# A change to a kernel

A Trainium2 kernel in Tile. Each change is traced through the code before it is run; then its result is given, and at the end why.

## The inputs

From the reference program:

~~~python
D_MODEL = 1024
BATCH = 1
SEQ = 512
DEPTH = 2
DEC_BATCH = 1
DEC_SEQ = 256
PAST_LEN = 128
D_MIX = D_MODEL
N_GROUPS = 4
W_GROUP = D_MIX // N_GROUPS
H_A = 4
NOPE_A = 64
ROPE_A = 32
V_A = W_GROUP // H_A
Q_LORA = 192
KV_LORA = 128
H_B = 4
DK_B = 32
DV_B = W_GROUP // H_B
W_C = W_GROUP
H_C = 4
BW_C = W_C // H_C
CONV_W = 4
CONV_PAD_L = CONV_W // 2
LRU_C = 8.0
H_D = 4
KV_H_D = 2
HD_D = W_GROUP // H_D
GRID_W = 64
ROPE_THETA = 500000.0
ROPE_FRAC = 4
MLA_ROPE_THETA = 10000.0
AXIAL_THETA = 10000.0
Q_BLOCK = 128
EPS = 1e-6
IN_SIZES = (Q_LORA, KV_LORA, ROPE_A, W_GROUP,
            H_B * 2 * DK_B, H_B * 2 * DK_B, H_B * DV_B, W_GROUP,
            W_C, W_GROUP,
            H_D * HD_D, KV_H_D * HD_D, KV_H_D * HD_D, W_GROUP)
N_IN = sum(IN_SIZES)
kernel_name = 'hybrid_hymba_encoder_two_groups'
~~~

The reference program's inputs, by name, type and shape:

~~~text
x_prompt: float32 [1, 512, 1024]
x_sample: float32 [1, 256, 1024]
c_prompt: float32 [1, 1024]
c_sample: float32 [1, 1024]
ada_w: float32 [2, 1024, 3072]
ada_b: float32 [2, 3072]
norm_g: float32 [2, 1024]
w_in: float32 [2, 1024, 2912]
mla_q_norm: float32 [2, 192]
mla_w_uq: float32 [2, 192, 384]
mla_kv_norm: float32 [2, 128]
mla_w_ukv: float32 [2, 128, 512]
diff_lambda: float32 [2, 4, 32]
diff_subln: float32 [2, 64]
lru_conv_w: float32 [2, 4, 256]
lru_conv_b: float32 [2, 256]
lru_wa: float32 [2, 2, 4, 64, 64]
lru_ba: float32 [2, 2, 256]
lru_wx: float32 [2, 2, 4, 64, 64]
lru_bx: float32 [2, 2, 256]
lru_lambda: float32 [2, 2, 256]
gqa_q_norm: float32 [2, 64]
gqa_k_norm: float32 [2, 64]
w_out: float32 [2, 1024, 1024]
final_norm: float32 [1024]
~~~

## The kernel

This version passes the check below. Parts that the changes do not touch are left out, as marked.

~~~python
import math
from contextlib import ExitStack
import numpy as np
import concourse.bass as bass
import concourse.tile as tile
from concourse import mybir
from concourse._compat import with_exitstack
F32 = mybir.dt.float32
F32R = mybir.dt.float32r
I32 = mybir.dt.int32
BF16 = mybir.dt.bfloat16
AF = mybir.ActivationFunctionType
ALU = mybir.AluOpType
AX = mybir.AxisListType
P = 128
D = 1024
KC = 8
T = 768
NT = 6
DEPTH = 2
EPS = 1e-6
GRP = ((0, 512), (512, 256))
GTILES = ((0, 1, 2, 3), (4, 5))
POS = (0, 1, 2, 3, 0, 1)
ROT_A = ["s", "tr", "acc"]
WO_ORD = ((1, 0), (0, 1), (1, 1))
ROT_B = ["acc", "tr"]
START = (("x", 0), ("x", 1), ("w", 0), ("w", 2), ("w", 1), ("w", 3), ("a",), ("a",), ("h", 0, 0), ("a",), ("a",), ("h", 0, 1), ("h", 1, 0), ("h", 1, 1))
ROT_C = ["s", "tr", "acc"]
GO_D, GO_A, GO_B = ((0, 1), (0, 1), (0, 1))
KORD = (6, 7, 4, 5, 0, 1, 2, 3)
F_D, F_A, F_B, F_C = ((0.897, 1.178), (0.494, 0.213), (1.2, 1.393), (1.833, 0.976))
MIX_A, MIX_B = (((3,), (3,)), ((0, 2, 1), (2, 0, 1)))
SPL = ((3, 0), (0, 0), (2, 0), None, (3, 1), (0, 1), (2, 1))
LATE = (3, 4)
LAG_D, LAG_A, LAG_B = ((1, 1), (1, 1), (1, 2))
FINE_D, FINE_A, FINE_B = ((1, 1), (1, 1), (0, 1))
DUE_D, DUE_A, DUE_B = ((0, 0), (0, -3), (0, 2))
PRE_D, PRE_A, PRE_B, UP_AT = ((0, 0), (0, 0), (0, 0), (5, 5))
EN_C, EN_N, EN_ML = ("gv", "va", "vvvg")
KQ, KN, EN_K = ((0, 0), (1, 1), "v")
EN_Z, EN_ZK = ("a", "v")
EN_Q = "v"
EN_X, EN_Y = ("v", "vvg")
EN_L = "g"
EN_E, EN_V = ("aav", "a")
ADA_T = ("wh", "wl") * 4
EN_T, EN_F, EN_W, EN_A = ("gvv", "gggv", "ggv", "gv")
EN_P, EN_D, EN_M = ("va", "vv", "va")
TCH = (("qd", 256), ("kdvd", 288), ("vb", 256), ("qb", 256), ("kb", 256), ("a", 320))
OFF = {}
_o = 0
for _n, _s in (("qa", 192), ("kva", 128), ("kra", 32), ("ga", 256), ("qb", 256), ("kb", 256),
               ("vb", 256), ("gb", 256), ("xc", 256), ("gc", 256), ("qd", 256), ("kd", 128),
               ("vd", 128), ("gd", 256)):
    OFF[_n] = (_o, _s)
    _o += _s
PR_NG, PR_SH, PR_SC, PR_CW, PR_CB, PR_BA, PR_BX, PR_LAM, PR_QN, PR_KN, PR_N = (
    0, 8, 16, 24, 32, 34, 38, 42, 46, 48, 49)
BR_GQ, BR_DL, BR_SUB, BR_N = 0, 256, 384, 448
@with_exitstack
def body(ctx, tc, I, O, dbg=None):
    nc = tc.nc
    dbg = dbg or {}
    pool = ctx.enter_context(tc.tile_pool(name="sb", bufs=1))
    ppool = ctx.enter_context(tc.tile_pool(name="ps", bufs=2, space=bass.MemoryType.PSUM))
    dpool = ctx.enter_context(tc.tile_pool(name="dr", bufs=1, space=bass.MemoryType.DRAM))
    BUFS = {"ws": 4, "wh": 6, "wl": 6, "b": 47, "p": 6, "pt": 6, "rot": 2, "tmp": 2, "t1": 4}
    cnt = [0]
    def sb(shape, dt=F32, tag=None, bufs=None):
        cnt[0] += 1
        nm = f"{tag or 'c'}_{cnt[0]}"
        tag = tag or nm
        return pool.tile(list(shape), dt, name=nm, tag=tag, bufs=bufs or BUFS.get(tag, 1))
    PBUFS = {"acc": 2, "s": 2, "tr": 3, "pv": 1}
    rot_acc = ["acc"]
    def ps(tag):
        cnt[0] += 1
        if tag == "acc":
            rot_acc.append(rot_acc.pop(0))
            tag = rot_acc[-1]
        return ppool.tile([P, 512], F32, name=f"{tag}_{cnt[0]}", tag=tag, bufs=PBUFS[tag])
    def gt(g, box, dt=F32R):
        if g == 0:
            return sb([P, 512], dt, tag="b")
        if not box:
            t = sb([P, 2, 256], dt, tag="b")
            box.extend([t[:, 1], t[:, 0]])
        return box.pop()
    def pair(g):
        box = []
        return gt(g, box), gt(g, box)
    def act(out, in_, f=AF.Copy, **kw):
        return nc.scalar.activation(out, in_, f, **kw)
    V = nc.vector
    G = nc.gpsimd
    xn0 = {}
    def first_load(tiles):
        for tt in tiles:
            x = sb([P, D], tag="p")
            nc.sync.dma_start(x, I["x"][tt * P:(tt + 1) * P, :])
            xn0[tt] = x[:, :512], x[:, 512:]
    first_load(GTILES[0])
    cT = sb([P, KC, 2])
    nc.sync.dma_start(cT, I["cT"])
    ct_ = sb([P, KC, 2])
    act(ct_, cT, AF.Tanh, scale=0.5)
    V.scalar_tensor_tensor(ct_, ct_, 1.0, cT, op0=ALU.add, op1=ALU.mult)
    cs = sb([P, KC, 32])
    G.memset(cs, 0.0)
    V.tensor_scalar(cs[:, :, 0:2], ct_, 0.5, None, op0=ALU.mult)
    sum4 = sb([P, 2])
    nc.sync.dma_start(sum4, I["sum4"])
    PRA = sb([P, DEPTH, PR_N])
    nc.sync.dma_start(PRA, I["PR"])
    ident = sb([P, P])
    nc.sync.dma_start(ident, I["ident"])
    c8 = sb([P, 2, 4, 8])
    c32 = sb([P, 2, 4, 32])
    bones = sb([P, 2])
    Z = sb([P, 512])
    G.memset(Z, 0.0)
    xd = dpool.tile([T, D], F32, name="xd", tag="xd")
    gd = dpool.tile([2 * DEPTH, D], F32, name="gd", tag="gd")
    def rsqrt(v, n, tag="rs_y", bufs=3):
        sh = sb([P, n], I32, tag="rs_s", bufs=3)
        V.tensor_single_scalar(sh, v.bitcast(I32), 1, op=ALU.logical_shift_right)
        y = sb([P, n], tag=tag, bufs=bufs)
        V.tensor_scalar(y.bitcast(I32), sh, -1.0, float(0x5F3759DF), op0=ALU.mult, op1=ALU.add)
        t = sb([P, n], tag="rs_t", bufs=3)
        for _ in range(3):
            V.scalar_tensor_tensor(t, y, -0.5, y, op0=ALU.mult, op1=ALU.mult)
            V.tensor_tensor(t, t, v, op=ALU.mult)
            V.scalar_tensor_tensor(y, t, 1.5, y, op0=ALU.add, op1=ALU.mult)
        return y
    A0, A1, A2 = 2 ** (-13 / 27), 2 ** (-4 / 9), 2 ** (-1 / 3)
    def rsqrt_neg(u):
        sh = sb([P, 1], I32, tag="rs_s", bufs=3)
        V.tensor_single_scalar(sh, u.bitcast(I32), 1, op=ALU.logical_shift_right)
        y = sb([P, 1], tag="rs_y", bufs=3)
        V.tensor_scalar(y.bitcast(I32), sh, -1.0, float(0x9EF9FA39), op0=ALU.mult, op1=ALU.add)
        t = sb([P, 1], tag="rs_t", bufs=3)
        for a in (A0, A1, A2):
            V.scalar_tensor_tensor(t, y, u, y, op0=ALU.mult, op1=ALU.mult)
            V.scalar_tensor_tensor(y, t, 3 * a * a, y, op0=ALU.add, op1=ALU.mult)
        return y
    def rms(ss, n, scale, tag="rs_y", bufs=3):
        v = sb([P, n], tag="rs_v", bufs=3)
        G.tensor_scalar(v, ss, scale, EPS, op0=ALU.mult, op1=ALU.add)
        return rsqrt(v, n, tag, bufs)
    def copy(e, dst, src):
        if e == "a":
            act(dst, src)
        else:
            V.tensor_copy(dst, src)
    def scaled(e, dst, src, f):
        if e == "a":
            act(dst, src, AF.Copy, scale=f)
        else:
            (G if e == "g" else V).tensor_scalar(dst, src, f, None, op0=ALU.mult)
    turn = {}
    def engine(es):
        turn[es] = i = turn.get(es, -1) + 1
        return {"g": G, "v": V}[es[i % len(es)]]
    def split_w(w, shape, th="wh", tl="wl", eng="g"):
        hi = sb(shape, F32R, tag=th) if isinstance(th, str) else th
        act(hi, w)
        lo = sb(shape, F32R, tag=tl) if isinstance(tl, str) else tl
        engine(eng).tensor_tensor(lo, w, hi.bitcast(F32), op=ALU.subtract)
        return hi, lo
    def ada_load(l, j, k, tag):
        w = sb([P, 512], tag=tag)
        nc.sync.dma_start(w, I["ada"][l, j, :, k * 512:(k + 1) * 512])
        return w
    def ada_chunk(l, j, evac, deep):
        acc = ps("acc")
        for k in range(KC):
            w = deep[j][k] if deep else ada_load(l, j, k, ADA_T[k])
            c = 32 * (k % 4)
            nc.tensor.matmul(acc[c:c + 32], cs[:, k], w, start=(k < 4), stop=(k >= 4))
        evac(acc)
    def ada_affine(l, PR, A, B, deep=None):
        for j in (0, 2, 1, 3):
            def evac(acc):
                row = sb([P, 512], tag="tmp")
                V.tensor_copy(row, acc)
                tr = ps("tr")
                for i in range(4):
                    nc.tensor.matmul(tr[:, 2 * i:2 * i + 2], row[:, i * P:(i + 1) * P], sum4, start=True, stop=True)
                src = tr[:, :8].rearrange("p (k g) -> p k g", g=2)
                ks = slice((j % 2) * 4, (j % 2) * 4 + 4)
                if j < 2:
                    b = PR[:, PR_SH:PR_SH + 8][:, ks].unsqueeze(2).to_broadcast([P, 4, 2])
                    V.tensor_tensor(B[:, ks], src, b, op=ALU.add)
                else:
                    b = PR[:, PR_SC:PR_SC + 8][:, ks].unsqueeze(2).to_broadcast([P, 4, 2])
                    g = PR[:, PR_NG:PR_NG + 8][:, ks].unsqueeze(2).to_broadcast([P, 4, 2])
                    V.tensor_tensor(A[:, ks], src, b, op=ALU.add)
                    V.tensor_scalar(A[:, ks], A[:, ks], 1.0, None, op0=ALU.add)
                    V.tensor_tensor(A[:, ks], A[:, ks], g, op=ALU.mult)
            ada_chunk(l, j, evac, deep)
            yield
    def ada_gate(l):
        for j in range(2):
            c = slice(j * 512, (j + 1) * 512)
            def evac(acc):
                b2 = sb([2, 512], tag="t5")
                nc.sync.dma_start(b2, I["adabg"][l, :, c].to_broadcast([2, 512]))
                row = sb([P, 512], tag="tmp")
                V.tensor_copy(row, acc)
                rows = ps("acc")
                nc.tensor.matmul(rows[:2], sum4, row, start=True, stop=True)
                V.tensor_tensor(b2, rows[:2], b2, op=ALU.add)
                nc.sync.dma_start(gd[2 * l:2 * l + 2, c], b2)
            ada_chunk(l, 4 + j, evac, None)
            yield
    def load_split(src, n, kg, ncol, tl="wl", th="wh", eng="g"):
        his, los = [], []
        for q in range(n):
            w = sb([P, kg, ncol], tag="ws")
            nc.sync.dma_start(w, src(q))
            hi, lo = split_w(w, [P, kg, ncol], th, tl, eng)
            his.append(hi)
            los.append(lo)
        return his, los
    def mm3(out, sh, sl, mh, ml, first, last):
        nc.tensor.matmul(out, sh, mh, start=first, stop=False)
        nc.tensor.matmul(out, sh, ml, start=False, stop=False)
        nc.tensor.matmul(out, sl, mh, start=False, stop=last)
    def dump(name, t):
        if name in dbg:
            nc.sync.dma_start(dbg[name], t)
    def sumsq(x, ss):
        junk = sb([P, 512], BF16, tag="tmp")
        act(junk[:, :x.shape[1]], x, AF.Square, accum_out=ss)
    def norm_half(x, ss):
        sumsq(x, ss[:, 0:1])
        V.tensor_scalar(ss[:, 0:1], ss[:, 0:1], -1.0 / D, -EPS, op0=ALU.mult, op1=ALU.add)
    def norm_whole(x, ss):
        sumsq(x, ss[:, 1:2])
        V.scalar_tensor_tensor(ss[:, 1:2], ss[:, 1:2], -1.0 / D, ss[:, 0:1], op0=ALU.mult, op1=ALU.add)
        return rsqrt_neg(ss[:, 1:2])
    def modulate(g, xns, A, B, h, ks=range(KC)):
        t0, n = GRP[g]
        for k in ks:
            tr = ps("tr")
            for i, xn in enumerate(xns):
                nc.tensor.transpose(tr[:, i * P:(i + 1) * P], xn[k // 4][:, (k % 4) * P:(k % 4 + 1) * P], ident)
            f = sb([P, 512], tag="tmp")
            act(f[:, :n], tr[:, :n], AF.Identity, scale=A[:, k, g:g + 1], bias=B[:, k, g:g + 1])
            hi, lo = pair(g)
            if EN_M[k % len(EN_M)] == "a":
                act(hi, f[:, :n])
            else:
                V.tensor_copy(hi, f[:, :n])
            engine(EN_ML).tensor_tensor(lo, f[:, :n], hi.bitcast(F32), op=ALU.subtract)
            h[0][k], h[1][k] = hi, lo
    PR = PRA[:, 0]
    A, B = (sb([P, KC, 2], tag="ada" + c, bufs=2) for c in "AB")
# ... lines 260 to 273 left out
    V.tensor_tensor(s2, s, s, op=ALU.mult)
    pl = sb([P, DEPTH, 4])
    V.memset(pl, 1.0 / 17)
    for k in range(15, 0, -2):
        V.tensor_tensor(pl, pl, s2, op=ALU.mult)
        V.tensor_scalar(pl, pl, 1.0 / k, None, op0=ALU.add)
    V.tensor_tensor(pl, pl, s, op=ALU.mult)
    nm = sb([P, DEPTH, 4])
    V.tensor_scalar(nm, lam, -1.0, 0.0, op0=ALU.mult, op1=ALU.max)
    V.scalar_tensor_tensor(pl, pl, 2.0, nm, op0=ALU.mult, op1=ALU.add)
    c4s = sb([P, DEPTH, 4])
    V.tensor_scalar(c4s, pl, -4.0, None, op0=ALU.mult)
    c2s = sb([P, DEPTH, 4])
    V.tensor_scalar(c2s, pl, -2.0, None, op0=ALU.mult)
    hbs = sb([P, DEPTH, 8])
    V.tensor_scalar(hbs, PRA[:, :, PR_BA:PR_BA + 8], 0.5, None, op0=ALU.mult)
    def first_norm(tiles):
        for tt in tiles:
            x = xn0[tt]
            ss = sb([P, 2], tag="ss", bufs=NT)
            norm_half(x[0], ss)
            r = norm_whole(x[1], ss)
            for xh in x:
                scaled(EN_N[tt // 4], xh, xh, r)
    H = [([None] * KC, [None] * KC) for _ in range(2)]
    for step in START:
        if step[0] == "x":
            if step[1]:
                first_load(GTILES[1])
            first_norm(GTILES[step[1]])
        elif step[0] == "w":
            deep[step[1]] = [ada_load(0, step[1], k, "b") for k in range(KC)]
        elif step[0] == "a":
            next(ada0)
        else:
            _, g, hf = step
            modulate(g, [xn0[tt] for tt in GTILES[g]], A, B, H[g], range(4 * hf, 4 * hf + 4))
    nc.sync.dma_start(c8, I["rope8"])
    nc.sync.dma_start(c32, I["rope32"])
    nc.sync.dma_start(bones, I["bones"])
    for l in range(DEPTH):
        if l:
            PR = PRA[:, l]
        BR = sb([P, BR_N], tag="pt")
        nc.sync.dma_start(BR, I["BR"][l])
        raw = sb([P, 2, 4, 64], tag="rot")
        nc.sync.dma_start(raw, I["rope64"])
        Ct = sb([P, 4, 2, 64], tag="pt")
        St = sb([P, 4, 2, 64], tag="pt")
        for qk in range(2):
            for i, dst in enumerate((Ct, St)):
                g = BR[:, BR_GQ + 128 * qk + 64 * i:BR_GQ + 128 * qk + 64 * (i + 1)]
                engine(EN_C).tensor_tensor(dst[:, :, qk], raw[:, i], g.unsqueeze(1).to_broadcast([P, 4, 64]), op=ALU.mult)
# ... lines 327 to 342 left out
        def token_load(ci):
            ncol = TCH[ci][1]
            base = sum(c for _, c in TCH[:ci]) * KC
            return load_split(
                lambda q: I["wt"][l, :, base + q * 2 * ncol:base + (q + 1) * 2 * ncol].rearrange(
                    "p (k c) -> p k c", k=2), 4, 2, ncol, eng=EN_T)
        def token_chunk(ci, evac, loaded=None):
            ncol = TCH[ci][1]
            his, los = loaded or token_load(ci)
            for tt in range(NT):
                acc = ps("acc")
                g = 0 if tt < 4 else 1
                s = slice(tt * P - GRP[g][0], (tt + 1) * P - GRP[g][0])
                hh, hl = H[g]
# ... lines 357 to 361 left out
        def feat_load(m):
            return load_split(
                lambda q: I["wf"][l, m, :, q * 512:(q + 1) * 512].rearrange("p (k c) -> p k c", k=4), 2, 4, P, eng=EN_F)
        def feat_tile(m, evac, loaded=None):
            his, los = loaded or feat_load(m)
            for g, (t0, n) in enumerate(GRP):
                acc = ps("acc")
                hh, hl = H[g]
                for k in range(KC):
                    mm3(acc[:, :n], his[k // 4][:, k % 4], los[k // 4][:, k % 4], hh[k], hl[k], k == 0, k == KC - 1)
                evac(g, t0, n, acc)
                yield
        def split_evac(hi, lo, src, scale=None):
            if scale is None:
                act(hi, src)
                V.tensor_tensor(lo, src, hi.bitcast(F32), op=ALU.subtract)
            else:
                act(hi, src, AF.Copy, scale=scale)
                V.scalar_tensor_tensor(lo, src, scale, hi.bitcast(F32), op0=ALU.mult, op1=ALU.subtract)
        og = [[None] * KC for _ in range(2)]
        def gate_in(k, g):
            return og[g][k]
        def gates(br, ahead):
            boxes = [], []
            w = feat_load(2 + 2 * br)
            for m in range(2):
                def evac(g, t0, n, acc):
                    t = sb([P, 512], tag="tmp")
                    act(t[:, :n], acc[:, :n], AF.Tanh, scale=0.5)
                    d = gate_in(2 * br + m, g)
                    if d is None:
                        d = og[g][2 * br + m] = gt(g, boxes[g], F32)
                        V.scalar_tensor_tensor(d, t[:, :n], 1.0, acc[:, :n], op0=ALU.add, op1=ALU.mult)
                    else:
                        V.scalar_tensor_tensor(t[:, :n], t[:, :n], 1.0, acc[:, :n], op0=ALU.add, op1=ALU.mult)
                        V.tensor_tensor(d, d, t[:, :n], op=ALU.mult)
                for i, _ in enumerate(feat_tile(2 + 2 * br + m, evac, w)):
                    if i == 0 and m == 0 and ahead:
                        w = feat_load(2 + 2 * br + 1)
                    yield
                if m == 0 and not ahead:
                    w = feat_load(2 + 2 * br + 1)
        def gate_mul(br, m, g, o, f=ALU.mult):
            n = GRP[g][1]
            k = 2 * br + m
            dump(f"o{l}_{br}_{m}_{g}", o[:, :n])
            if og[g][k] is None:
                og[g][k] = o
            else:
                V.tensor_tensor(og[g][k], og[g][k], o[:, :n], op=ALU.mult)
        def softmax(scores, g, h2, den=None):
            n = GRP[g][1]
            pt = sb([P, 2, n], tag="p")
            mx = sb([P, 2], tag="mx", bufs=4)
            if den is None:
                den = sb([P, 2], tag="den", bufs=8)
            if n == 512:
                views = [ps("s"), ps("s")]
            else:
                b = ps("s")
                views = [b[:, :256], b[:, 256:]]
            for i in range(2):
                scores(views[i], h2 * 2 + i)
            if n == 512:
                for i in range(2):
                    V.tensor_reduce(mx[:, i:i + 1], views[i], axis=AX.X, op=ALU.min)
            else:
                V.tensor_reduce(mx, b.rearrange("p (a c) -> p a c", a=2), axis=AX.X, op=ALU.min)
            for i in range(2):
                act(pt[:, i], views[i], AF.Exp, bias=mx[:, i:i + 1], scale=-1.0, accum_out=den[:, i:i + 1])
            return pt, den
        def transpose_pv(Ps, g, vt, done):
            t0, n = GRP[g]
            nk = n // P
            pv = ps("pv")
            for k0 in range(0, nk, 2):
                pts = []
                for kt in (k0, k0 + 1):
                    tr = ps("tr")
                    for qt in range(nk):
                        nc.tensor.transpose(tr[:, qt * P:(qt + 1) * P],
                                            Ps[qt // 2][:, qt % 2, kt * P:(kt + 1) * P], ident)
                    pt = sb([P, 512], tag="pt")
                    copy(EN_E[kt % len(EN_E)], pt[:, :n], tr[:, :n])
                    pts.append(pt)
                for i in range(2):
                    nc.tensor.matmul(pv[64 * i:64 * i + 64, :n], vt[g][:, k0 + i], pts[i][:, :n],
                                     start=(k0 == 0), stop=(k0 + 2 == nk))
                yield
            done(pv)
        def o_evac(o, j, pv, n):
            dst = o[64 * j:64 * j + 64, :n]
            act(dst, pv[64:128, :n])
            V.tensor_tensor(dst, pv[:64, :n], dst, op=ALU.add)
        pipe, late = [], []
        def push(job):
            for e in late:
                e[0] -= 1
            while late and late[0][0] <= 0:
                late.pop(0)[1]()
            pipe.append(job)
            if job:
                job["stacks"]()
                job["age"] = 0
                yield
            for j in pipe[::-1]:
                if j is None:
                    continue
                if j is not job:
                    j["age"] += 1
                    if j["age"] == j["lag"]:
                        yield from j["soft"]()
                    elif j["age"] == j["lag"] + 1:
                        pipe.remove(j)
                        yield from j["pv"]()
        def flush():
            while any(pipe):
                for _ in push(None):
                    pass
            pipe.clear()
            while late:
                late.pop(0)[1]()
        def plain_job(stacks, scores, vt, j, g, o, after):
            n = GRP[g][1]
            st = {}
            def soft():
                st["P"] = []
                for h2 in range(n // 256):
                    pt, den = softmax(lambda out, qt: scores(out, qt, *st["qk"]), g, h2)
                    V.reciprocal(den, den)
                    for i in range(2):
                        scaled(EN_P[i], pt[:, i], pt[:, i], den[:, i:i + 1])
                    st["P"].append(pt)
                    yield
            def pv():
                yield from transpose_pv(st["P"], g, vt, lambda pv: o_evac(o, j, pv, n))
                after()
            return {"stacks": lambda: st.__setitem__("qk", stacks()), "soft": soft, "pv": pv, "w": n // 256}
        def v_tiles(nh):
            boxes = [], []
            both = [[gt(g, boxes[g], F32).rearrange("p (t d) -> p t d", d=P) for g in range(2)] for _ in range(nh // 2)]
            return both, [[both[h // 2][g][:, :, 64 * (h % 2):64 * (h % 2) + 64] for g in range(2)] for h in range(nh)]
        def v_evac(both, tt, src):
            g, i0 = (0, tt) if tt < 4 else (1, tt - 4)
            for i, vt in enumerate(both):
                copy(EN_V[i % len(EN_V)], vt[g][:, i0], src[:, P * i:P * i + P])
        def transposed(src, g, rows=P):
            tr = ps("tr")
            for i, tt in enumerate(GTILES[g]):
                nc.tensor.transpose(tr[:rows, i * P:(i + 1) * P], src(tt), ident)
            return tr
        def gqa():
            qr = sb([P, NT, 256], tag="rot")
            kr = sb([P, NT, 256], tag="rot")
            ssq = sb([P, NT, 4], tag="ssq")
            ssk = sb([P, NT, 2], tag="ssk")
            both, Vs = v_tiles(2)
            def rope64(dst, z, ss, tt, qk, nh):
                z3 = z.rearrange("p (h d) -> p h d", h=nh)
                zs = z.rearrange("p (h r d) -> p h r d", r=2, d=32)[:, :, ::-1, :]
                sq = sb([P, 256], tag="t1")
                act(sq[:, :nh * 64], z, AF.Square)
                V.tensor_reduce(ss, sq[:, :nh * 64].rearrange("p (h d) -> p h d", h=nh), axis=AX.X, op=ALU.add)
                ct = Ct[:, POS[tt], qk].unsqueeze(1).to_broadcast([P, nh, 64])
                st = St[:, POS[tt], qk].rearrange("p (r d) -> p r d", r=2).unsqueeze(1).to_broadcast([P, nh, 2, 32])
                a = sb([P, 256], tag="t1")
                V.tensor_tensor(a[:, :nh * 64].rearrange("p (h d) -> p h d", h=nh), z3, ct, op=ALU.mult)
                b = sb([P, 256], tag="t1")
                V.tensor_tensor(b[:, :nh * 64].rearrange("p (h r d) -> p h r d", r=2, d=32), zs, st, op=ALU.mult)
                V.tensor_tensor(dst, a[:, :nh * 64], b[:, :nh * 64], op=ALU.add)
            def evac_q(tt, acc):
                rope64(qr[:, tt], acc[:, :256], ssq[:, tt], tt, 0, 4)
            def evac_k(tt, acc):
                rope64(kr[:, tt, :128], acc[:, :128], ssk[:, tt], tt, 1, 2)
                v_evac(both, tt, acc[:, 128:256])
                z = acc[:, 256:288]
                a = sb([P, 32], tag="t2", bufs=2)
                V.tensor_tensor(a, z, c32[:, 0, POS[tt]], op=ALU.mult)
                b = sb([P, 32], tag="t2", bufs=2)
                V.tensor_tensor(b.rearrange("p (r d) -> p r d", r=2), z.rearrange("p (r d) -> p r d", r=2)[:, ::-1],
                                c32[:, 1, POS[tt]].rearrange("p (r d) -> p r d", r=2), op=ALU.mult)
                V.tensor_tensor(kpe[:, tt], a, b, op=ALU.add)
            def norm_q():
                rq = rms(ssq.rearrange("p a b -> p (a b)"), 24, 1.0 / 64)
                for tt in range(NT):
                    q3 = qr[:, tt].rearrange("p (h d) -> p h d", h=4)
                    V.tensor_tensor(q3, q3, rq[:, tt * 4:tt * 4 + 4].unsqueeze(2).to_broadcast([P, 4, 64]), op=ALU.mult)
            def norm_k():
                rk = rms(ssk.rearrange("p a b -> p (a b)"), 12, 1.0 / 64)
                for tt in range(NT):
                    k3 = kr[:, tt].rearrange("p (h e d) -> p h e d", h=2, e=2)
                    kn = sb([P, 128], tag="t1")
                    V.tensor_tensor(kn.rearrange("p (h d) -> p h d", h=2),
                                    kr[:, tt, :128].rearrange("p (h d) -> p h d", h=2),
                                    rk[:, tt * 2:tt * 2 + 2].unsqueeze(2).to_broadcast([P, 2, 64]), op=ALU.mult)
                    copy(EN_K, k3, kn.rearrange("p (h d) -> p h d", h=2).unsqueeze(2).to_broadcast([P, 2, 2, 64]))
            both_ways = [(0, evac_q, norm_q), (1, evac_k, norm_k)][::1 - 2 * KQ[l]]
            (c0, e0, n0), (c1, e1, n1) = both_ways
# ... lines 560 to 568 left out
            for g in GO_D:
                n = GRP[g][1]
                for p in range(2):
                    tr = transposed(lambda tt: kr[:, tt, p * P:(p + 1) * P], g)
                    kh, kl = pair(g)
                    split_evac(kh[:, :n], kl[:, :n], tr[:, :n], -64 ** -0.5)
                    tr = transposed(lambda tt: qr[:, tt, p * P:(p + 1) * P], g)
                    Q = pair(g)
                    for j, q in enumerate(Q):
                        split_evac(q[:64, :n], q[64:, :n], tr[64 * j:64 * j + 64, :n])
                    st[g, p] = kh, kl, Q
            def scores(out, qt, q, kh, kl):
                s = q[:, qt * P:(qt + 1) * P]
                nc.tensor.matmul(out, s, kh, start=True, stop=False)
                nc.tensor.matmul(out, s, kl, start=False, stop=True)
            def attn():
                for g in GO_D:
                    box = []
                    for p in range(2):
                        kh, kl, Q = st[g, p]
                        o = gt(g, box, F32)
                        for j, q in enumerate(Q):
                            yield plain_job(lambda q=q, kh=kh, kl=kl: (q, kh, kl), scores, Vs[p], j, g, o,
                                            lambda g=g, p=p, j=j, o=o: gate_mul(3, p, g, o) if j else None)
            jobs["d"] = attn
        def diff():
            both, Vs = v_tiles(4)
            def evac_v(tt, acc):
                v_evac(both, tt, acc)
            yield from token_chunk(2, evac_v)
            qr = sb([P, NT, 256], tag="rot")
            kr = sb([P, NT, 256], tag="rot")
            def mk(dst):
                def evac(tt, acc):
                    copy(EN_Q, dst[:, tt], acc[:, :256])
                    z = dst[:, tt].rearrange("p (s d) -> p s d", s=8)[:, :, 0:8]
                    zs = dst[:, tt].rearrange("p (s r d) -> p s r d", s=8, d=4)[:, :, 0:2, :][:, :, ::-1, :]
                    R = engine(EN_X)
                    a = sb([P, 8, 8], tag="t3", bufs=2)
                    R.tensor_tensor(a, z, c8[:, 0, POS[tt]].unsqueeze(1).to_broadcast([P, 8, 8]), op=ALU.mult)
                    b = sb([P, 8, 8], tag="t3", bufs=2)
                    R.tensor_tensor(b.rearrange("p s (r d) -> p s r d", r=2), zs,
                                    c8[:, 1, POS[tt]].rearrange("p (r d) -> p r d", r=2).unsqueeze(1).to_broadcast(
                                        [P, 8, 2, 4]), op=ALU.mult)
                    R.tensor_tensor(z, a, b, op=ALU.add)
# ... lines 614 to 616 left out
            def stacks(cp, s, g):
                n = GRP[g][1]
                sl = slice(32 * s, 32 * s + 32)
                q, k = pair(g)
                for i, src in enumerate((cp[0], cp[0], cp[1])):
                    nc.sync.dma_start(q[32 * i:32 * i + 32, :n].bitcast(F32), src[sl, :n].bitcast(F32))
                for i, src in enumerate((cp[2], cp[3], cp[2])):
                    nc.sync.dma_start(k[32 * i:32 * i + 32, :n].bitcast(F32), src[sl, :n].bitcast(F32))
                return q, k
            def job(g, cp, half, j, o, dens, after):
                n = GRP[g][1]
                st = {}
                def soft():
                    st["P"] = []
                    for h2 in range(n // 256):
                        (p1, d1), (p2, d2) = [softmax(
                            lambda out, qt: nc.tensor.matmul(out, q[:96, qt * P:(qt + 1) * P], k[:96], start=True,
                                                             stop=True), g, h2, d) for (q, k), d in
                            zip(st["qk"], (dens[:, 2 * h2:2 * h2 + 2, 2 * half + j], None))]
                        V.reciprocal(d2, d2)
                        V.scalar_tensor_tensor(d2, d2, nlam, d1, op0=ALU.mult, op1=ALU.mult)
                        for i in range(2):
                            V.scalar_tensor_tensor(p1[:, i], p2[:, i], d2[:, i:i + 1], p1[:, i],
                                                   op0=ALU.mult, op1=ALU.add)
                        st["P"].append(p1)
                        yield
                def pv():
                    yield from transpose_pv(st["P"], g, Vs[2 * half + j], lambda pv: o_evac(o, j, pv, n))
                    after()
                return {"stacks": lambda: st.__setitem__("qk", [stacks(cp(), 2 * j + i, g) for i in range(2)]),
                        "soft": soft, "pv": pv, "w": n // 256}
            def attn():
                for g in GO_B:
                    n = GRP[g][1]
                    box2 = []
                    os_ = [gt(g, box2, F32) for _ in range(2)]
                    dens = sb([P, n // P, 4], tag="dens", bufs=2)
                    for half in range(2):
                        box = []
                        def cp(half=half, box=box, g=g, n=n):
                            if not box:
                                for src, scale in ((qr, None), (kr, -32 ** -0.5)):
                                    tr = transposed(lambda tt: src[:, tt, half * P:(half + 1) * P], g)
                                    box.extend(pair(g))
                                    split_evac(box[-2], box[-1], tr[:, :n], scale)
                            return box
                        for j in range(2):
                            yield job(g, cp, half, j, os_[half], dens,
                                      lambda g=g, os_=os_, dens=dens, last=(half and j): post(g, os_, dens) if last else None)
            def post(g, os_, dens):
                t0, n = GRP[g]
                nt = n // P
                ss = ps("tr")
                for m in range(2):
                    sq = sb([P, 512], tag="tmp")
                    act(sq[:, :n], os_[m][:, :n], AF.Square)
                    for i in range(nt):
                        c = i * 4 + 2 * m
                        nc.tensor.matmul(ss[:, c:c + 2], sq[:, i * P:(i + 1) * P], bones, start=True, stop=True)
                v = sb([P, nt * 4], tag="s2")
                d = dens.rearrange("p t h -> p (t h)")
                V.scalar_tensor_tensor(v, d, EPS, d, op0=ALU.mult, op1=ALU.mult)
                V.scalar_tensor_tensor(v, ss[:, :nt * 4], 1.0 / 64, v, op0=ALU.mult, op1=ALU.add)
                r = rsqrt(v, nt * 4)
                late.append([LATE[l], lambda: post2(g, os_, r)])
            def post2(g, os_, r):
                t0, n = GRP[g]
                nt = n // P
                tr = ps("tr")
                for i in range(nt):
                    nc.tensor.transpose(tr[:4, i * P:(i + 1) * P], r[:, i * 4:i * 4 + 4], ident)
                act(Z[:4, :n], tr[:4, :n])
                for m in range(2):
                    gate_mul(1, m, g, os_[m])
                for m in range(2):
                    bc = ps("tr")
                    nc.tensor.matmul(bc[:, :n], subS[:, m], Z[:, :n], start=True, stop=True)
                    d = og[g][2 + m]
                    V.tensor_tensor(d[:, :n], bc[:, :n], d[:, :n], op=ALU.mult)
                posted.append(g)
            jobs["b"] = attn
        def mla(ahead):
            lat = [pair(g) + pair(g) + pair(g) for g in range(2)]
            rq = [None] * NT
            def evac(tt, acc):
                g = 0 if tt < 4 else 1
                qh, ql, (ch, cl) = lat[g][0:4:2], lat[g][1:4:2], lat[g][4:6]
                z = sb([P, 320], tag="pt")
                copy(EN_Z, z, acc[:, :320])
                ss = sb([P, 2], tag="ssa", bufs=2)
                j = sb([P, 256], tag="t1")
                act(j[:, :192], z[:, :192], AF.Square, accum_out=ss[:, 0:1])
                act(j[:, :128], z[:, 192:], AF.Square, accum_out=ss[:, 1:2])
                V.tensor_scalar(ss[:, 0:1], ss[:, 0:1], 128.0 / 192.0, None, op0=ALU.mult)
                r = rq[tt] = rms(ss, 2, 1.0 / 128, "rsq", NT + 2)
                zk = sb([P, 256], tag="t1")
                scaled(EN_ZK, zk[:, :128], z[:, 192:], r[:, 1:2])
                tr = ps("tr")
# ... lines 715 to 732 left out
            qr = [sb([P, NT, 192], tag="rot") for _ in range(2)]
            both, Vs = v_tiles(4)
            for g, tiles in enumerate(GTILES):
                qh, ql, (ch, cl) = lat[g][0:4:2], lat[g][1:4:2], lat[g][4:6]
                for ti, tt in enumerate(tiles):
# ... lines 738 to 745 left out
                    for i in range(2):
# ... lines 747 to 749 left out
                        R = engine(EN_Y)
# ... lines 751 to 759 left out
            def keys(g, p, kp):
                n = GRP[g][1]
                ch, cl = lat[g][4:6]
                acc = ps("tr")
                mm3(acc[:, :n], wkvh[0][:, 0, p * P:(p + 1) * P], wkvl[0][:, 0, p * P:(p + 1) * P], ch, cl, True, True)
                K = []
# ... lines 766 to 771 left out
                return K
            def scores(out, qt, qh, ql, kh, kl):
                s = slice(qt * P, (qt + 1) * P)
                mm3(out, qh[:96, s], ql[:96, s], kh[:96], kl[:96], True, True)
            def attn():
                for g in GO_A:
                    n = GRP[g][1]
                    kp, box = [], []
                    for p in range(2):
                        o = gt(g, box, F32)
                        K = []
                        def stacks(j, g=g, p=p, K=K, kp=kp, n=n):
                            if not kp:
                                tr = transposed(lambda tt: kpe[:, tt], g, 32)
                                kp.append(gt(g, []))
                                split_evac(kp[0][:32], kp[0][32:64], tr[:32, :n], -96 ** -0.5)
                            if not K:
                                K.extend(keys(g, p, kp[0]))
                            qh, ql = pair(g)
                            tr = transposed(lambda tt: qr[p][:, tt, j * 96:(j + 1) * 96], g, 96)
                            split_evac(qh[:96], ql[:96], tr[:96, :n])
                            return (qh, ql) + K[j]
# ... lines 794 to 800 left out
                w = sb([P, 4, P], tag="ws")
# ... lines 802 to 807 left out
                def evac(g, t0, n, acc):
                    xp = sb([P, n + 3], tag="tmp")
                    G.memset(xp[:, :2], 0.0)
                    G.memset(xp[:, 2 + n:3 + n], 0.0)
                    act(xp[:, 2:2 + n], acc[:, :n])
                    xv = xvs[g]
                    cw = PR[:, PR_CW + 4 * ct:PR_CW + 4 * ct + 4]
                    V.tensor_scalar(xv, xp[:, :n], cw[:, 0:1], PR[:, PR_CB + ct:PR_CB + ct + 1],
                                    op0=ALU.mult, op1=ALU.add)
                    for j in range(1, 4):
                        V.scalar_tensor_tensor(xv, xp[:, j:j + n], cw[:, j:j + 1], xv, op0=ALU.mult, op1=ALU.add)
# ... lines 819 to 829 left out
                            acc = ps("tr")
# ... lines 831 to 854 left out
        def split_o(br, g):
            f = 0.25 if br == 2 else 0.5
            for k in (2 * br, 2 * br + 1):
                hi, lo, o = *pair(g), og[g][k]
                act(hi, o, AF.Copy, scale=f)
                V.scalar_tensor_tensor(lo, o, f, hi.bitcast(F32), op0=ALU.mult, op1=ALU.subtract)
                O2[g][k] = hi, lo
                yield
        W = {}
        def w_half(hf, slots):
            for k, (tl, th) in zip(KORD, slots):
                w = sb([P, 512], tag="ws")
                nc.sync.dma_start(w, I["wo"][l, hf, :, k * 512:(k + 1) * 512])
                W[hf, k] = split_w(w, [P, 512], th, tl, EN_W)
                yield
# ... lines 870 to 872 left out
        def chain(*gens):
            for g in gens:
                yield from g
        def take(gen, n=10 ** 6):
            for _ in range(n):
                if next(gen, 0) == 0:
                    break
# ... lines 880 to 901 left out
        if l + 1 < DEPTH:
            A, B = (sb([P, KC, 2], tag="ada" + c, bufs=2) for c in "AB")
            ada.append(ada_affine(l + 1, PRA[:, l + 1], A, B))
        ada = chain(*ada, ada_gate(l))
        def mixed(brs, ahead):
            for br in brs:
                gen = gates(br, ahead)
                while True:
                    n = 0
                    for _ in range(2):
# ... lines 912 to 930 left out
        rot_acc[:] = ["acc"]
        xsrc = I["x"] if l == 0 else xd
        xs = [[None, None] for _ in range(NT)]
        sst = [None] * NT
        last = l + 1 == DEPTH
        Hn = [([None] * KC, [None] * KC) for _ in range(2)]
        if last:
            fn = [None, None]
        def w_out(g, hf):
            c = slice(hf * 512, (hf + 1) * 512)
            bc = sb([P, 512], tag="b")
            nc.sync.dma_start(bc, gd[2 * l + g:2 * l + g + 1, c].to_broadcast([P, 512]))
            for ti, tt in enumerate(GTILES[g]):
                if g == ga and hf == 0:
                    x = sb([P, 512], tag="b")
                else:
                    if ti % 2 == 0:
                        pair = sb([P, 2, 512], tag="p")
# ... lines 949 to 951 left out
                s = slice(ti * P, (ti + 1) * P)
                halves = last and (g, hf) == WO_ORD[-1] and tt == GTILES[g][-1]
                for p in ((slice(0, 256), slice(256, 512)) if halves else (slice(0, 512),)):
                    acc = ps("acc")
                    for k in KORD:
                        mm3(acc[:, p], O2[g][k][0][:, s], O2[g][k][1][:, s], *(w[:, p] for w in W[hf, k]),
                            k == KORD[0], k == KORD[-1])
                    t = sb([P, 512], tag="tmp")
                    V.tensor_tensor(t[:, p], acc[:, p], bc[:, p], op=ALU.mult)
                    V.tensor_tensor(x[:, p], x[:, p], t[:, p], op=ALU.add)
                    if halves and p.start == 0:
                        sumsq(x[:, p], sst[tt][:, 1:2])
                        V.scalar_tensor_tensor(sst[tt][:, 0:1], sst[tt][:, 1:2], -1.0 / D, sst[tt][:, 0:1],
# ... lines 965 to 967 left out
                if hf == 0:
                    sst[tt] = sb([P, 2], tag="ss", bufs=NT)
                    norm_half(x, sst[tt])
                    if last:
                        G.tensor_tensor(x, x, fn[0], op=ALU.mult)
                else:
                    r = norm_whole(x[:, 256:] if halves else x, sst[tt])
                    x0 = xs[tt][0]
                    act(x0, x0, AF.Copy, scale=r)
                    if last:
                        V.scalar_tensor_tensor(x, x, r, fn[1], op0=ALU.mult, op1=ALU.mult)
                        nc.sync.dma_start(O["y"][tt * P:(tt + 1) * P, :512], x0)
                        nc.sync.dma_start(O["y"][tt * P:(tt + 1) * P, c], x)
                    else:
                        act(x, x, AF.Copy, scale=r)
                yield
            if hf and not last:
                modulate(g, [xs[tt] for tt in GTILES[g]], A, B, Hn[g])
        ga, gb = GO_B
        def rest():
            while ga not in posted:
                yield
            if last:
                fnt = sb([P, D], tag="p")
                nc.sync.dma_start(fnt, I["fn"])
                fn[:] = fnt[:, :512], fnt[:, 512:]
            yield from split_o(1, ga)
            yield from w_out(ga, 0)
        w0 = w_half(0, [("wl", "wh")] * 4 + [("b", "b")] * 4)
        fill = chain(mixed(MIX_B[l], PRE_B[l]), ada, *[w0 if e is None else split_o(e[0], GO_B[e[1]]) for e in SPL], rest())
        js = list(jobs["b"]())
        weave(js[:4], fill, F_B[l], LAG_B[l], FINE_B[l], DUE_B[l])
# ... lines 1000 to 1002 left out
        take(split_o(1, gb))
        big = [sb([P, 3, 512], F32R, tag="rot") for _ in range(2)]
        take(w_half(1, [("b", "b")] * 2 + [(big[0][:, i], big[1][:, i]) for i in range(3)] + [("pt", "pt")] * 3))
        rot_acc[:] = ROT_C
        for g, hf in WO_ORD:
# ... lines 1008 to 1010 left out
        H = Hn
def _rope_tab(half, theta, pos):
    e = (np.arange(half, dtype=np.float32) / np.float32(half)).astype(np.float64)
    inv = np.power(np.float64(theta), -e).astype(np.float32)
    ang = (np.asarray(pos, np.float32)[:, None] * inv[None, :]).astype(np.float32).astype(np.float64)
    return np.cos(ang).astype(np.float32), np.sin(ang).astype(np.float32)
def _tok(a):
    return a.reshape(4, P, -1).transpose(1, 0, 2)
_PERM64 = np.concatenate([np.arange(0, 16), np.arange(32, 48), np.arange(16, 32), np.arange(48, 64)])
def _layout(inp):
    f = {k: np.asarray(v) for k, v in inp.items()}
    pos = np.arange(512)
    out = {}
    out["ident"] = np.eye(P, dtype=np.float32)
    c, s = _rope_tab(4, 500000.0, pos)
    out["rope8"] = np.stack([_tok(np.concatenate([c, c], 1)), _tok(np.concatenate([-s, s], 1))], 1)
# ... lines 1027 to 1050 left out
    PR = np.zeros((DEPTH, P, PR_N), np.float32)
# ... lines 1052 to 1059 left out
    PR[:, :96, PR_QN:PR_QN + 2] = f["mla_q_norm"].reshape(DEPTH, 2, 96).transpose(0, 2, 1)
    PR[:, :, PR_KN] = f["mla_kv_norm"]
    out["PR"] = PR.transpose(1, 0, 2)
    BR = np.zeros((DEPTH, BR_N), np.float32)
    sw = np.concatenate([np.arange(32, 64), np.arange(0, 32)])
    for i, n in enumerate(("gqa_q_norm", "gqa_k_norm")):
        g = f[n][:, _PERM64]
        BR[:, BR_GQ + 128 * i:BR_GQ + 128 * i + 64] = g
        BR[:, BR_GQ + 128 * i + 64:BR_GQ + 128 * i + 128] = g[:, sw]
    BR[:, BR_DL:BR_DL + 128] = f["diff_lambda"].reshape(DEPTH, 128)
    BR[:, BR_SUB:BR_SUB + 64] = f["diff_subln"]
    out["BR"] = np.repeat(BR[:, None], P, axis=1)
    w = f["w_in"]
    def cols(n):
        o, s = OFF[n]
        c = np.arange(o, o + s)
        if n in ("qd", "kd"):
            c = c.reshape(-1, 64)[:, _PERM64].ravel()
        return c
    tc_cols = [cols("qd"), np.concatenate([cols("kd"), cols("vd"), cols("kra")]), cols("vb"), cols("qb"), cols("kb"),
               np.concatenate([cols("qa"), cols("kva")])]
    out["wt"] = np.concatenate([w[:, :, c].reshape(DEPTH, KC, P, len(c)).transpose(0, 2, 1, 3).reshape(DEPTH, P, -1)
                                for c in tc_cols], 2)
    fc = np.concatenate([cols(n) for n in ("xc", "ga", "gb", "gc", "gd")])
    out["wf"] = w[:, :, fc].reshape(DEPTH, KC, P, 10, P).transpose(0, 3, 2, 1, 4).reshape(DEPTH, 10, P, KC * P)
    wuq = np.zeros((DEPTH, P, 2, 384), np.float32)
    wuq[:, :96] = f["mla_w_uq"].reshape(DEPTH, 2, 96, 384).transpose(0, 2, 1, 3)
    out["wuq"] = wuq
    kv = f["mla_w_ukv"].reshape(DEPTH, P, 4, 128)
    out["wukv"] = np.concatenate([kv[..., :64].reshape(DEPTH, P, 256), kv[..., 64:].reshape(DEPTH, P, 256)], 2)
    wl = np.zeros((DEPTH, P, 8, P), np.float32)
    for gi, n in enumerate(("lru_wa", "lru_wx")):
        for d in range(2):
            for h in range(4):
                o = 64 * (h % 2)
                wl[:, o:o + 64, gi * 4 + d * 2 + h // 2, o:o + 64] = f[n][:, d, h]
    out["wlru"] = wl
    wo = f["w_out"]
    out["wo"] = wo.reshape(DEPTH, KC, P, 2, 512).transpose(0, 3, 2, 1, 4).reshape(DEPTH, 2, P, KC * 512)
    out["fn"] = np.repeat(f["final_norm"][None], P, axis=0)
    return {k: np.ascontiguousarray(v) for k, v in out.items()}
def kernel(**inputs):
    import concourse.bacc as bacc
    from concourse.bass_utils import run_bass_kernel_spmd
    arrays = _layout(inputs)
    nc = bacc.Bacc("TRN2", target_bir_lowering=False, num_devices=1)
    I = {n: nc.dram_tensor(n, a.shape, mybir.dt.from_np(a.dtype), kind="ExternalInput").ap()
         for n, a in arrays.items()}
    O = {"y": nc.dram_tensor("y", (T, D), F32, kind="ExternalOutput").ap()}
    with tile.TileContext(nc) as tc:
        body(tc, I, O)
    r = run_bass_kernel_spmd(nc, [arrays], core_ids=[0])
    y = r.results[0]["y"]
    return (y[None, :512], y[None, 512:])
~~~

## The check

Each version is built for the chip and then run in the instruction-level simulator with its race detector on. The run must end, and the outputs must be finite and agree with the reference within bounds. A version can fail by a data race, a semaphore race, a deadlock, NaN or inf, wrong values, a read of memory that it has not written, or a refusal by the build. The simulator fills memory that was never written with NaN and refuses most reads of bytes that still belong to an earlier tile. Tile gives a tile its slot at its first write; tiles of one tag take their slots in the order in which the code first writes them, while other ready work may be reordered; a deadlock over slots is found when the kernel is built.

## Change 1, to the kernel above

~~~diff
--- before.py
+++ after.py
@@ -1106,7 +1106,7 @@
     I = {n: nc.dram_tensor(n, a.shape, mybir.dt.from_np(a.dtype), kind="ExternalInput").ap()
          for n, a in arrays.items()}
     O = {"y": nc.dram_tensor("y", (T, D), F32, kind="ExternalOutput").ap()}
-    with tile.TileContext(nc) as tc:
+    with tile.TileContext(nc, linearize=True) as tc:
         body(tc, I, O)
     r = run_bass_kernel_spmd(nc, [arrays], core_ids=[0])
     y = r.results[0]["y"]
~~~

### Trace

1. There is one hunk. `with tile.TileContext(nc) as tc:` becomes `with tile.TileContext(nc, linearize=True) as tc:`. No buffer, bank, tag, shape, index, operand or engine name in `body` is altered. What changes is the freedom to reorder: instructions are now to be issued in the order the code writes them.

2. What could this break? Values do not depend on the order chosen, because dependencies still come from tile accesses. A fixed order adds edges that all point forward in program order, and data dependencies point forward too. A cycle can arise only through slots: a first write at position i that waits for the release of an older tile whose last access is at a position after i. So each tag needs its live tiles, counted in written order, to stay within `bufs`.

3. Start, tag "p" (6): `first_load(GTILES[0])` writes 4 and step ("x",1) writes 2 more, so 6 are live. The last readers are the transposes in `modulate`, and `softmax` writes "p" only later. This closes at exactly 6.

4. Start, tag "b" (47): four "w" steps load 4*8 = 32. Steps a, a consume j = 0 and 2 through `deep[j][k]`, leaving 16. ("h",0,0) adds 4 pairs, giving 24. The next a, a free 16, leaving 8. ("h",0,1) gives 16, and group 1 adds 8 two-view tiles, giving 24. This closes well under 47.

5. Weights: `load_split` with n = 4 writes each "ws" and splits it at once, so "ws" (4) closes. It leaves 4 "wh" and 4 "wl" live. In `gates` one `feat_load` (2) is live at a time, 2 of 6, since `PRE_A` and `PRE_B` are 0 and nothing is taken ahead. Calls to `token_load` ahead of use lie partly in omitted lines.

6. Softmax "p": `for j in pipe[::-1]` runs the newer job's `soft` before the older job's `pv`. With n = 512 the older `diff` job holds 2, the newer holds 1 finished tile, and its second h2 writes 2. The total is 5. In the last layer `fnt` in `rest` takes one too, but only after `ga` is in `posted`, when these tiles are free again. `p2` is last read in the loop just after, so this closes at 5 of 6.

7. PSUM: are banks held across a yield? `softmax` takes two "s" tiles and finishes both Exp reads without yielding. `transpose_pv` holds "pv" (1) across yields, but `yield from j["pv"]()` runs through `done(pv)` before another pv starts. "tr" is taken and copied out inside each block; `feat_tile` yields after `evac`. These are consistent with 2+2+3+1 = 8 banks.

8. Small tags: `rope64` takes three "t1" of 4, two of them live at once. `r` from `post` stays in "rs_y" (3) until `post2`; `norm_whole` takes another, and even two posts plus one would make only 3. "ss" holds 6 from hf 0 to hf 1 with bufs = 6. "dens" has 2 for two groups.

9. Output phase, "b": O2 holds 16 + 8 = 24, `w0` holds 8, `w_half(1, ...)` holds 4, `x` of (0,0) holds 4, and `bc` holds 1, for 41 in total. The next layer's 16 `Hn` tiles for group 0 come after (0,1), the last reader of O2[0]. Three ("pt","pt") pairs need all 6 "pt"; the attention users precede them. "big" takes both "rot" slots after the diff jobs.

10. The "rot" tag (2) is the sharp place: raw; qr and kr of `gqa`; two qr of `mla`; qr and kr of `diff`; big. `gqa` reads its pair while filling `st[g, p]`, before attention. `mla` reads qr inside `stacks`, during its attention. If `diff` were woven there and wrote qr before the last `stacks`, a linear order would deadlock. `weave`, and the lines that choose that fill, are left out, so nothing shown establishes such an overlap.

11. Engine-side checks: no new operand appears, and GpSimd still never names PSUM in the printed lines. Runtime semaphores are still generated by the framework. Space is unchanged, since tags and `bufs` are unchanged.

12. Weighing: every printed tag fits in written order, several exactly at the limit, which suggests that the written order was itself arranged to fit. The riskiest access is the reuse of "rot" between `mla` and `diff`; it is not closed by a printed line, but no printed line shows a failure. The forecast is a pass, slower, with a slot deadlock as the main alternative.

Verdict before the run: it passes the check (chance of passing: 70 in 100).

### Result

The version deadlocked.

~~~text
DeadlockException: Deadlock detected!
Tile b_968_4110 (needed by I-4114, InstDMACopy from kernel.py::624) is waiting for a slot of tag 'b' of pool 'sb' (bufs=47); all of that tag's slots are held by b_105_365, b_106_366, b_109_376, b_110_377, b_113_387, b_114_388, b_117_398, b_118_399, b_127_445, b_128_446, b_131_456, b_132_457, b_135_467, b_136_468, b_139_478, b_140_479, b_143_487, b_146_495, b_149_503, b_152_511, b_155_519, b_158_527, b_161_535, b_164_543, b_298_1182, b_340_1308, b_419_1683, b_532_2093, b_578_2257, b_641_2496, b_761_2982, b_762_2983, b_763_2984, b_799_3242, b_800_3247, b_862_3615, b_918_3943, b_919_3944, b_920_3 [cut]
If the tiles on a line above must be live at the same time, raise bufs= for their tag or give some of them another tag.
  line 1109, in kernel: with tile.TileContext(nc, linearize=True) as tc:
~~~

## Trying a fix

Tile `b_968_4110` is the `k` of a `diff` stack; line 624 is its first write. `linearize=True` set this off: readers of older tiles can no longer move ahead. Of the visible holders, `b_105` to `b_164` are the 24 `H` tiles, awaiting the gates in `fill`. Fifteen more reach `b_920`, where the message is cut; likely they are nine `og` tiles, three value tiles and stacks of the second job. The third job needs four `cp` tiles and four stack tiles before the second job's `soft` runs: 24 + 9 + 3 + 4 + 4 + 4 = 48, against 47. A repair must end the reads of `H` before these stacks; finishing `mixed` first does so without more space. `LAG_B` of 2 keeps three jobs' stacks in layer 1, the same slip, so it becomes 1.

~~~diff
--- before.py
+++ after.py
@@ -34,5 +34,5 @@
 SPL = ((3, 0), (0, 0), (2, 0), None, (3, 1), (0, 1), (2, 1))
 LATE = (3, 4)
-LAG_D, LAG_A, LAG_B = ((1, 1), (1, 1), (1, 2))
+LAG_D, LAG_A, LAG_B = ((1, 1), (1, 1), (1, 1))
 FINE_D, FINE_A, FINE_B = ((1, 1), (1, 1), (0, 1))
 DUE_D, DUE_A, DUE_B = ((0, 0), (0, -3), (0, 2))
@@ -995,5 +995,6 @@
             yield from w_out(ga, 0)
         w0 = w_half(0, [("wl", "wh")] * 4 + [("b", "b")] * 4)
-        fill = chain(mixed(MIX_B[l], PRE_B[l]), ada, *[w0 if e is None else split_o(e[0], GO_B[e[1]]) for e in SPL], rest())
+        take(mixed(MIX_B[l], PRE_B[l]))
+        fill = chain(ada, *[w0 if e is None else split_o(e[0], GO_B[e[1]]) for e in SPL], rest())
         js = list(jobs["b"]())
         weave(js[:4], fill, F_B[l], LAG_B[l], FINE_B[l], DUE_B[l])
~~~

The gates add three `og` tiles but free 24 `H` tiles before any `diff` stack. Even with the listed splits and `w0` finished early, the demand is about 18 + 3 + 3 + 8 + 1 + 4 + 8 = 45 of 47. Buffer sizes stay the same. The risks are the left-out lines of `weave` and `mixed`, the shorter `fill` reaching `w0` sooner, and another tag at its limit in layer 1 or the output phase. A pass is somewhat likelier than not. Chance of passing: 57 in 100.

The patched version passed the check.

The run confirms that the patched version is free of the deadlock with `linearize=True` kept. It was not run on a chip. It cures the fault and gives up the weaving of `mixed` with the attention of `diff`. "A repair must end the reads of `H`" is too strong: a smaller demand on "b" elsewhere could also do. The `LAG_B` hunk, which assumes how the left-out `weave` uses it, was not tested alone and is not proven. The message names the 24 `H` tiles but is cut before the last holders; the split of the other tiles in the sum of 48, and the estimate of 45, rest partly on left-out lines, and the pass does not confirm them one by one.

## Why change 1 failed

A fixed order closes only if, at every first write, the live tiles of its tag counted in written order fit `bufs`; a use written later cannot run first to free a slot. Before the change, first writes of one tag kept their order too, but other ready work could overtake the waiting DMA and release tiles, so 47 sufficed.

On a chip. The build stops while the instructions are being ordered, so no program exists and nothing reaches a chip.

The trace in hindsight. Step 2 stated the right test, but no step applied it to "b" during attention. Step 4 counted the start, step 9 the output phase (41). Step 12 then claimed "every printed tag fits in written order" and read limits met exactly as evidence of design; that was assumed.

The parts of a sum for group 0 of `diff` were in print: `H`, the outputs kept in `og`, the value tiles, one `cp` box, and the stacks of two adjacent jobs, since `push` calls `job["stacks"]()` before the older job's `soft`. How much of `og` is live and how far the gates have come rest on left-out lines, but a total so near 47, with `H` kept for the `MIX_B` gates, should have turned the forecast.

Step 10 suspected the right kind of fault on the wrong tag, "rot". The patched version passes in a fixed order with "rot" unchanged.

To carry over. When a change takes away the scheduler's freedom to reorder, compare the live tiles of every tag, counted in written order, with its `bufs` at each first write. Begin with the largest shared tag at the busiest phase, here attention with its woven filler; the start and the end alone are not enough.
